# A change to a kernel

A Trainium2 kernel in raw Bass. Each change is traced through the code before it is run; then its result is given, and at the end why.

## The inputs

From the reference program:

~~~python
D_MODEL = 1024
BATCH = 1
SEQ = 1024
DEPTH = 2
DEC_BATCH = 8
DEC_SEQ = 16
PAST_LEN = 1024
CHUNK = 64
N_MIXERS = 2
N_ATT_LAYERS = (DEPTH + 1) // 2
N_MLP_LAYERS = DEPTH // 2
N_HEADS = 8
QK_NOPE_DIM = 128
QK_ROPE_DIM = 64
V_HEAD_DIM = 128
Q_LORA_RANK = 384
KV_LORA_RANK = 256
ROPE_THETA = 10000.0
Q_BLOCK = 128
SGU_CHUNK = 128
SGU_WIDTH = D_MODEL
SGU_GROUPS = 8
SGU_GROUP_DIM = SGU_WIDTH // SGU_GROUPS
D_FF = 4 * D_MODEL
EPS = 1e-6
kernel_name = 'hybrid_mla_chunkmlp_streaming_step'
_drawn_inputs = setup_inputs
def setup_inputs(seed: int = 0) -> dict:
    key = jax.random.key(seed)
    ks = iter(jax.random.split(key, 48))
    def nrm(shape, scale):
        return jax.random.normal(next(ks), shape, jnp.float32) * scale
    def gain(shape):
        return 1.0 + nrm(shape, 0.05)
    NA, NB = N_ATT_LAYERS, N_MLP_LAYERS
    return {
        'x_prompt': nrm((BATCH, SEQ, D_MODEL), 1.0),
        'x_sample': nrm((DEC_BATCH, DEC_SEQ, D_MODEL), 1.0),
        'cache_ckv': nrm((NA, DEC_BATCH, PAST_LEN, KV_LORA_RANK), 1.0),
        'cache_kpe': nrm((NA, DEC_BATCH, PAST_LEN, QK_ROPE_DIM), 1.0),
        'c_prompt': nrm((BATCH, D_MODEL), 1.0),
        'c_sample': nrm((DEC_BATCH, D_MODEL), 1.0),
        'ada_w': nrm((DEPTH, D_MODEL, 6 * D_MODEL), 0.5 * D_MODEL ** -0.5),
        'ada_b': nrm((DEPTH, 6 * D_MODEL), 0.02),
        'norm1_g': gain((DEPTH, D_MODEL)),
        'norm2_g': gain((DEPTH, D_MODEL)),
        'ffn_w1': nrm((DEPTH, D_MODEL, D_FF), D_MODEL ** -0.5),
        'ffn_w2': nrm((DEPTH, D_FF, D_MODEL), D_FF ** -0.5),
        'mla_w_in': nrm((NA, D_MODEL, Q_LORA_RANK + KV_LORA_RANK + QK_ROPE_DIM), D_MODEL ** -0.5),
        'mla_g_qa': gain((NA, Q_LORA_RANK)),
        'mla_g_kva': gain((NA, KV_LORA_RANK)),
        'mla_w_q_up': nrm((NA, Q_LORA_RANK, N_HEADS * (QK_NOPE_DIM + QK_ROPE_DIM)), Q_LORA_RANK ** -0.5),
        'mla_w_uk': nrm((NA, KV_LORA_RANK, N_HEADS, QK_NOPE_DIM), KV_LORA_RANK ** -0.5),
        'mla_w_uv': nrm((NA, KV_LORA_RANK, N_HEADS, V_HEAD_DIM), KV_LORA_RANK ** -0.5),
        'mla_g_qn': gain((NA, QK_NOPE_DIM)),
        'mla_g_qr': gain((NA, QK_ROPE_DIM)),
        'mla_g_kn': gain((NA, QK_NOPE_DIM)),
        'mla_g_kr': gain((NA, QK_ROPE_DIM)),
        'mla_w_o': nrm((NA, N_HEADS * V_HEAD_DIM, D_MODEL), (N_HEADS * V_HEAD_DIM) ** -0.5),
        'cm_w_in': nrm((NB, D_MODEL, 2 * SGU_WIDTH), D_MODEL ** -0.5),
        'cm_g_v': gain((NB, SGU_WIDTH)),
        'cm_w_s': nrm((NB, SGU_GROUPS, SGU_CHUNK, SGU_CHUNK), SGU_CHUNK ** -0.5),
        'cm_b_s': gain((NB, SGU_GROUPS, SGU_CHUNK)),
        'cm_w_o': nrm((NB, SGU_WIDTH, D_MODEL), SGU_WIDTH ** -0.5),
    }
def setup_inputs(seed=0):
    import zlib
    import numpy as np
    out = dict(_drawn_inputs(seed))
    spreads = {}
    factors = {'cache_ckv': 3.66,
     'cache_kpe': 6.95,
     'mla_g_qa': 8.0,
     'mla_g_qn': 8.0,
     'mla_g_qr': 8.0,
     'mla_g_kn': 8.0,
     'cm_b_s': 5.901}
    for name, (base, spread) in spreads.items():
        noise = np.random.default_rng([zlib.crc32(name.encode()), seed]).standard_normal(out[name].shape)
        drawn = base * np.exp(spread * noise) if base else spread * noise
        out[name] = __import__('jax').numpy.asarray(drawn.astype(out[name].dtype))
    for name, factor in factors.items():
        out[name] = (out[name] * factor).astype(out[name].dtype)
    return out
~~~

## The kernel

This version passes the check below. Parts that the changes do not touch are left out, as marked.

~~~python
from contextlib import ExitStack
import numpy as np
import concourse.bass as bass
from concourse import mybir
F32 = mybir.dt.float32
F32R = mybir.dt.float32r
BF16 = mybir.dt.bfloat16
ALU = mybir.AluOpType
ACT = mybir.ActivationFunctionType
AX = mybir.AxisListType
P = 128
D = 1024
KT = D // P
SEQ = 1024
# ... lines 15 to 17 left out
NTOK = TT * P
SAMPLE = TT - 1
# ... lines 20 to 107 left out
def latent_phase(nc, psum, io, ident, c_silu, far, cqT, ckvT, krT, ahead):
# ... lines 109 to 112 left out
    with Phase(nc, "lat") as ph:
# ... lines 114 to 172 left out
        with nc.Block() as block:
# ... lines 174 to 215 left out
            def _(pool):
# ... lines 217 to 225 left out
                def rms(t):
                    pool.wait_ge(ss_ready, t + 1)
                    c = slice(t % 2, t % 2 + 1)
# ... lines 229 to 245 left out
            def _(act):
# ... lines 247 to 276 left out
                def latT_split(t):
                    cols = slice(tiles[t] * P, (tiles[t] + 1) * P)
                    act.wait_ge(latT_raw, t + 1)
                    act.activation(cqT[0][:, :, cols], psum[:, 6, 0:QL].rearrange("p (k n) -> p k n", k=QT), ACT.Copy)
                    act.activation(ckvT[0][:, :, cols], psum[:, 7, 0:KL].rearrange("p (k n) -> p k n", k=2), ACT.Copy)
                    act.activation(krT[0][:, cols], psum[:, 7, KL:KL + P], ACT.Copy).then_inc(latT_hi_ready, 1)
# ... lines 283 to 314 left out
            def _(dve):
                step = Steps(dve, dve_step)
                def norm(t):
                    if t == 0:
                        dve.wait_ge(stab_ready, 1)
                    if t == 1:
                        dve.wait_ge(tab_ready, 2)
                    def halves(a):
                        return a.rearrange("p (a n) -> p a n", a=2)
                    scale, shift = ((psum[:, 2:4, :], psum[:, 4:6, :]) if t == 0 else
                                    (halves(scale_t[:]), halves(shift_t[:])))
                    dve.wait_ge(rstd_ready, t + 1)
                    if t >= 1:
                        dve.wait_ge(h_ready, t)
                    step.run(dve.scalar_tensor_tensor(halves(xn[:]), halves(x[:, t % 2, :]), rstd[:, t % 2:t % 2 + 1],
                                                      scale, ALU.mult, ALU.mult))
                    if t == 0:
                        dve.wait_ge(stab_ready, 2)
                    if t >= 2:
                        dve.wait_ge(hT_raw, 2 * t - 2)
                    dve.tensor_tensor(halves(h[:, t % 2, :]), halves(xn[:]), shift, ALU.add).then_inc(h_ready, 1)
# ... lines 336 to 339 left out
                def hT_split(t):
                    for half in range(2):
                        dve.wait_ge(hT_hi_ready, 2 * t + half + 1)
                        ks = slice(4 * half, 4 * half + 4)
# ... lines 344 to 366 left out
                def latT_split(t):
                    cols = slice(tiles[t] * P, (tiles[t] + 1) * P)
                    dve.wait_ge(latT_hi_ready, t + 1)
                    dve.tensor_tensor(cqT[1][:, :, cols], psum[:, 6, 0:QL].rearrange("p (k n) -> p k n", k=QT),
                                      f(cqT[0][:, :, cols]), ALU.subtract)
                    dve.tensor_tensor(ckvT[1][:, :, cols], psum[:, 7, 0:KL].rearrange("p (k n) -> p k n", k=2),
                                      f(ckvT[0][:, :, cols]), ALU.subtract)
                    dve.tensor_tensor(krT[1][:, cols], psum[:, 7, KL:KL + P], f(krT[0][:, cols]),
# ... lines 375 to 388 left out
                norm(0)
# ... lines 390 to 394 left out
                norm(1)
                norm(2)
                for slot in range(TT + 2):
# ... lines 398 to 401 left out
                    if 3 <= slot + 2 < TT:
                        norm(slot + 2)
# ... lines 404 to 475 left out
def prompt_attention_phase(nc, psum, io, ident, c_silu, cqT, ckvT, krT, ahead):
# ... lines 477 to 479 left out
    GR = T // 2
    N = 2 * 2 * GR
    GN = 2 * GR
# ... lines 483 to 489 left out
    before = [sum(len(c) for c in chunks[:n]) for n in range(N + 1)]
# ... lines 491 to 494 left out
    with Phase(nc, "patt") as ph:
# ... lines 496 to 549 left out
        ahead.outputs_stored = [(stored[0], 16 + 16 * PAIRS * GN // 2), (stored[1], 16 + 16 * PAIRS * GN // 2),
# ... lines 551 to 558 left out
        with nc.Block() as block:
            @block.sync
            def _(sp):
# ... lines 562 to 582 left out
                def pair(p, last):
# ... lines 584 to 596 left out
                    for g in range(GN):
                        j, grp = g // GR, g % GR
                        sp.wait_ge(o_ready, p * GN + (2 + g + 1))
# ... lines 600 to 659 left out
            def _(act):
# ... lines 661 to 681 left out
                def tileT(p, t):
                    b, toks = 6, slice(t * P, (t + 1) * P)
# ... lines 684 to 705 left out
                def probsT(p, n):
                    g, i = n // 2, n % 2
                    for c, (k0, k1) in enumerate(chunks[n]):
                        m = before[n] + c
                        act.wait_ge(pT_raw, p * C + (1 + m + 1))
                        act.wait_ge(pv_ready, p * GN + (g + 1))
# ... lines 712 to 714 left out
                def out(p, g):
                    act.wait_ge(pv_ready, p * GN + (2 + g + 1))
                    act.wait_ge(stored[g % 2], p * (16 * GN // 2) + 16 * (g // 2 + 1))
# ... lines 718 to 722 left out
                def pair(p, last):
# ... lines 724 to 742 left out
                    out(p, GN - 1)
# ... lines 744 to 749 left out
            def _(dve):
# ... lines 751 to 771 left out
                def tileT(p, t, step):
                    b, toks = 6, slice(t * P, (t + 1) * P)
# ... lines 774 to 807 left out
                def probsT(p, n):
                    g, i = n // 2, n % 2
                    for c, (k0, k1) in enumerate(chunks[n]):
                        m = before[n] + c
                        part = (slice(None), slice(k0, k1), slice(i * P, (i + 1) * P))
# ... lines 813 to 856 left out
            def _(pe):
# ... lines 858 to 860 left out
                def tokT(p, t):
                    b, s = 6, t % 2
                    pe.wait_ge(tokT_ready, p * T + (t + 2))
                    if t == 0:
                        pe.wait_ge(o_ready, p * GN + 2)
# ... lines 866 to 881 left out
                def mod1_step(p, i):
                    if i == 1:
                        pe.wait_ge(guest_ready, p + 1)
                    if i == 3:
                        pe.wait_ge(o_ready, p * GN + (GN - 1))
# ... lines 887 to 892 left out
                def scores(p, n):
                    j, g, i = unit(n)
                    width, toks = key_tiles(n) * P, slice((2 * g + i) * P, (2 * g + i + 1) * P)
# ... lines 896 to 900 left out
                    for c in range(0, width, 512):
                        keys = slice(c, min(c + 512, width))
# ... lines 903 to 921 left out
                def values(p, g):
                    j, s = g // GR, g % 2
                    pe.wait_ge(pT_ready, p * C + (2 + before[2 * g + 2]))
                    pe.wait_ge(o_ready, p * GN + (g + 1))
# ... lines 926 to 937 left out
                for p in range(PAIRS):
# ... lines 939 to 964 left out
                    values(p, GN - 1)
class Ahead:
# ... lines 967 to 994 left out
    def project_sample(self, pe, cqT, ckvT, psum):
        QT, toks = QL // P, slice(SAMPLE * P, NTOK)
# ... lines 997 to 1018 left out
    def project(self, pe, p, t, cqT, ckvT, psum):
        QT, b, toks = QL // P, 2 * (t % 3), slice(t * P, (t + 1) * P)
# ... lines 1021 to 1036 left out
    def load_latents(self, sp, io, b, q):
        keys = slice(q * PAST // 4, (q + 1) * PAST // 4)
        sp.dma_start(self.lT_raw[:, :, keys], io["cacheT"][b, :, :, keys]).then_inc(self.lT_in[q], 16)
    def load_positions(self, sp, io, b, q):
        keys = slice(q * PAST // 4, (q + 1) * PAST // 4)
        sp.dma_start(self.kpeT[0:DR, keys], io["kpeT"][b, :, keys]).then_inc(self.kpe_in[q], 16)
def sample_query_phase(nc, psum, io, ident, cqT, ckvT, krT, wuk, qe, qrT, s_new, ahead):
    ended = Phase.ended(ahead.semaphores())
    HW, hr = DN + DR, DR // 2
    toks = slice(SAMPLE * P, NTOK)
    with Phase(nc, "sq") as ph:
# ... lines 1048 to 1065 left out
        def heads(half):
            return slice(4 * half, 4 * half + 4)
        with nc.Block() as block:
            @block.sync
            def _(sp):
# ... lines 1071 to 1074 left out
                for stored, count in ahead.outputs_stored:
                    sp.wait_ge(stored, count)
# ... lines 1077 to 1140 left out
            def _(pe):
# ... lines 1142 to 1160 left out
                own = [slice(b * TS, (b + 1) * TS) for b in range(NB)]
# ... lines 1162 to 1169 left out
def sample_attention_phase(nc, psum, io, ident, wuk, qe, qrT, s_new, a, ahead):
# ... lines 1171 to 1176 left out
    with Phase(nc, "satt") as ph:
# ... lines 1178 to 1226 left out
        with nc.Block() as block:
# ... lines 1228 to 1275 left out
            def _(pool):
# ... lines 1277 to 1282 left out
                def tail(b, q):
                    pool.wait_ge(l_hi_ready, b * 4 + (q + 1))
                    part = (slice(None), slice(2 * q, 2 * q + 2))
# ... lines 1286 to 1310 left out
            def _(act):
                def lT_split(b, t):
# ... lines 1313 to 1315 left out
                    keys = slice(t * P, (t + 1) * P)
# ... lines 1317 to 1328 left out
                def before(b, slot):
                    if slot < 4:
                        part = (slice(None), slice(2 * slot, 2 * slot + 2))
# ... lines 1332 to 1424 left out
            def _(dve):
                def lT_split(b, t):
                    keys = slice(t * P, (t + 1) * P)
# ... lines 1428 to 1447 left out
                def tail(b, slot, step):
# ... lines 1449 to 1458 left out
                    if slot in (4, 5):
                        c = slot - 4
                        part = (slice(None), slice(4 * c, 4 * c + 4))
# ... lines 1462 to 1531 left out
            def _(pe):
                def keys(b, t):
                    k, tile = banks(t), slice(t * P, (t + 1) * P)
# ... lines 1535 to 1592 left out
                def project(t, k):
                    if t == 0:
                        pe.wait_ge(a.wo_ready, k + 1)
                    for half in range(2):
                        cols = slice(half * 512, half * 512 + 512)
                        mm = mm3(pe, psum[:, o_bank(t) + half, :], a.m_hi[t][:, k, :], a.m_lo[t][:, k, :],
                                 a.w_hi[:, a.wo_hi_at[k], cols], a.w_lo[:, k, cols], k == 0, k == KT - 1)
# ... lines 1600 to 1639 left out
GN = NTOK // 4
# ... lines 1641 to 1647 left out
A11, A12, A21, A22 = range(4)
S1, S2, S4 = range(4, 7)
S3 = A21
P1, P2, P3, P4, P5, P6, P7 = range(7)
X, Y = range(2)
HB11, HT1, HT2, HB21, HT3, HT4, HB22 = range(7)
HB12 = HT3
H_FACTORS = {P1: (A11, HB11), P2: (A12, HB21), P3: (S4, HB22), P4: (A22, HT4),
             P5: (S1, HT1), P6: (S2, HT2), P7: (S3, HT3)}
H_ORDER = (P1, P5, P6, P2, P7, P4, P3)
UNITS = 2 * len(H_ORDER)
HI0, LO0 = (HB11, HB21, HB22, HT1, HT3, HT2, HT4), (HB11, HT1, HT3, HT2, HB21, HT4, HB22)
HI1, LO1 = (HB11, HB21, HT1, HT2, HB22, HT3, HT4), (HB11, HT1, HT2, HB21, HT3, HT4, HB22)
SEEN = SEQ - 3 * GN
# ... lines 1662 to 1664 left out
FACTORS = {P1: (A11, B11), P2: (A12, B21), P3: (S4, B22), P4: (A22, T4), P5: (S1, T1), P6: (S2, T2), P7: (S3, T3)}
# ... lines 1666 to 1669 left out
C22, C11, C12, C21 = range(4)
# ... lines 1671 to 1677 left out
def pieces_done(a, par, n):
    return 16 * (n + par) + a.layer * 16 * (SLABS + par)
# ... lines 1680 to 1682 left out
def token_parts(t):
    parts, n = [], t * P
    while n < (t + 1) * P:
        block = n // GN
        end = min((t + 1) * P, (block + 1) * GN)
        parts.append((block // 2, block % 2, n - block * GN, n - t * P, end - n))
        n = end
    return parts
class Counts:
    def __init__(self, ph):
        sem, sems = ph.sem, ph.sems
        self.w1_in, self.w1_sum, self.w1_hi_ready, self.w1_ready = (
            sems("w1_in", 2), sem("w1_sum"), sem("w1_hi_ready"), sem("w1_ready"))
        self.hid_ready, self.snap, self.c21_ready = sem("hid_ready"), sem("snap"), sem("c21_ready")
        self.hid_read, self.sq_ready = sem("hid_read"), sem("sq_ready")
        self.piece_stored = [sems(f"piece_stored{par}", 2) for par in range(2)]
# ... lines 1699 to 1705 left out
class Half:
    def __init__(self, nc, ph, layer, counts):
# ... lines 1708 to 1729 left out
        shape = [P, GK, GN]
        raw_lo = [[both(f"h{g}{s}", at[g][s], shape) for s in range(7)] for g in range(2)]
        self.h_raw = [[x[0] for x in raw_lo[g]] for g in range(2)]
        self.h_lo = [[x[1] for x in raw_lo[g]] for g in range(2)]
        self.h_hi = [[sb(f"h{g}{s}_hi", kb + 4.5 * s, shape, F32R) for s in range(7)]
                     for g, kb in enumerate((hb + 31.5, wb))]
        self.w_q, self.w_qlo, self.w_r, self.w_rlo, self.w_qhi, self.w_rhi = [], [], [], [], [], []
        for u, (lo_q, lo_r, hi_q, hi_r) in enumerate((
                (lo0, 178, 162, 186), (wb + 45, wb + 53, hi1, 170),
                (hb, wb + 31.5, hb + 31.5, wb), (hb + 22.5, wb + 21, hb + 54, wb + 37.5))):
            for raw, lo, hi, name, n, kb, hi_kb in ((self.w_q, self.w_qlo, self.w_qhi, "q", 4, lo_q, hi_q),
                                                    (self.w_r, self.w_rlo, self.w_rhi, "r", 3, lo_r, hi_r)):
# ... lines 1742 to 1745 left out
        self.piece = [[sb(f"piece{par}{i}", kb, [P, 2, 2, GN]) for i, kb in enumerate(kbs)]
                      for par, kbs in enumerate(((192, 196.5), (201, 154)))]
        self.sums = {s: sb(f"sum{s}", kb, [P, PAIRS, P]) for s, kb in ((S1, 144), (S2, 176), (S4, 184))}
        self.sum8 = sb("sum8", 217.25, [P, P])
        self.snap_p1 = sb("snap_p1", wb + 59, [P, 2, GN])
        self.snap_u2 = sb("snap_u2", wb + 61.25, [P, 2, GN])
        self.snap_u3 = sb("snap_u3", 215, [P, 2, GN])
# ... lines 1753 to 1778 left out
        self.h_ready, self.hT_raw, self.hT_out = sem("h_ready"), sem("hT_raw"), sem("hT_out")
        self.pool_step = sem("pool_step")
        self.t0_ready, self.t1_ready, self.t1_pool = sem("t0_ready"), sem("t1_ready"), sem("t1_pool")
# ... lines 1782 to 1801 left out
def tokens(t):
    return slice(t * P, (t + 1) * P)
# ... lines 1804 to 1852 left out
class Pair:
    def __init__(self, a, off, m=None):
        self.layer, self.off, self.m, self.par = a.layer, off, m, off % 2
        self.first, self.last = m is None and off == 0, m is None and off == FFS - 1
    def index(self, each, n):
        fixed = each * self.off + n
        return fixed if self.m is None else self.m * (2 * each) + fixed
    def count(self, each, n=0, more=0):
        return self.index(each, n + self.layer * (FFS * each + more))
    def times(self, ahead=0):
        turn = (self.off + ahead) // 2 + self.layer * FFS // 2
        return 16 * turn if self.m is None else self.m * 16 + 16 * turn
    def piece_free(self):
        return self.times() + 16 * self.par * (self.layer + 1)
def unit_done(i, product, g):
    if i.first:
        return i.count(UNITS, 7 * g + H_ORDER.index(product) + 1)
    return i.count(UNITS, 2 * H_ORDER.index(product) + g + 1)
def hid_reads(i, n):
    return i.count(3, n if i.first else 3 + n, 3)
def c21_takes(i, n):
    return i.count(1, n if i.first else 1 + n, 1)
def mlp_stages(nc, psum, io, ident, c_silu, first):
# ... lines 1876 to 1900 left out
    with Phase(nc, "mlp") as ph, nc.Block() as block:
# ... lines 1902 to 1904 left out
        def _(sp):
# ... lines 1906 to 1926 left out
            def load_w1(a, i, ahead):
                par = (i.par + ahead) % 2
                sp.dma_start(a.w_q[par][:].rearrange("p (f s) n -> p f (s n)", f=2), w1_pairs[a.layer][i.index(1, ahead)]
                             ).then_inc(a.c.w1_in[par], 16)
            def store_piece(a, i, f):
                if f == 1:
                    sp.wait_ge(a.c.sq_ready, i.count(2, 1))
                else:
                    sp.wait_ge(a.c.sum_ready, i.count(N_SUM, 1))
                sp.dma_start(hid[i.index(2, f)], a.piece[i.par][f][:].rearrange("p a b n -> p (a b n)")
                             ).then_inc(a.c.piece_stored[i.par][f], 16)
            def store_sums(a, i):
                sp.wait_ge(a.c.sum_ready, i.count(N_SUM, N_SUM))
                for place, s in enumerate((S1, S2, S4)):
# ... lines 1941 to 1946 left out
            def load_w2(a, i, e):
                u = w2_unit(i, e)
                sp.dma_start(a.w_q[u][:].rearrange("p (f s) n -> p f (s n)", f=2), w2_pairs[a.layer][2 * (i % SLABS) + e]
                             ).then_inc(a.c.w2_in[e], 16)
            def hidden_stored(a, i):
                for par in range(2):
                    for f in range(2):
                        sp.wait_ge(a.c.piece_stored[par][f], pieces_done(a, par, i % SLABS + 1))
# ... lines 1955 to 1973 left out
            def project_steps(a):
                sp.wait_ge(a.wo_ready, KT)
                load_w1(a, Pair(a, 0), 0)
# ... lines 1977 to 1989 left out
                load_w1(a, Pair(a, 0), 1)
# ... lines 1991 to 1995 left out
            def hidden_steps(a):
                with sp.Fori(0, FFS // 2 - 1) as m:
                    for before, i in ((Pair(a, 0, m), Pair(a, 1, m)), (Pair(a, 1, m), Pair(a, 2, m))):
                        sp.wait_ge(a.c.hid_ready, i.count(UNITS))
                        load_w1(a, i, 1)
                        store_pair(a, before)
                i = Pair(a, FFS - 1)
                sp.wait_ge(a.c.hid_ready, i.count(UNITS))
                slab = SLABS * a.layer
                load_w2(a, slab, 0)
                store_pair(a, Pair(a, FFS - 2))
# ... lines 2007 to 2011 left out
                sp.wait_ge(a.c.hid_ready, i.count(UNITS, UNITS))
# ... lines 2013 to 2082 left out
            for b in range(NB):
                rows = slice(b * TS, (b + 1) * TS)
# ... lines 2085 to 2126 left out
        def _(act):
# ... lines 2128 to 2144 left out
            def take_hT(a, t):
                for half in range(2):
                    act.wait_ge(a.hT_raw, 2 * t + half + 1)
                    turned = psum[:, half, :].rearrange("p (k n) -> p k n", k=GK)
                    for grp, side, to, of, n in token_parts(t):
                        slot = (HB21, HB22)[side] if half else (HB11, HB12)[side]
                        last = act.activation(a.h_raw[grp][slot][:, :, to:to + n], turned[:, :, of:of + n], ACT.Copy)
                last.then_inc(a.hT_out, 1)
            def split_h(a, grp, slot):
                if grp == 0:
                    if slot in (HB11, HB21, HB22):
                        act.wait_ge(a.hT_out, 5)
                    else:
                        act.wait_ge(a.t0_ready, (HT1, HT3, HT2, HT4).index(slot) + 1)
                elif slot in (HB11, HB21):
                    act.wait_ge(a.hT_out, 7)
                    act.wait_ge(a.o_ready, TT)
                elif slot == HB22:
                    act.wait_ge(a.hT_out, TT)
                elif slot == HT3:
                    act.wait_ge(a.t1_pool, 2)
                else:
                    act.wait_ge(a.t1_ready, 4 + (HT1, HT2, HT4).index(slot))
                act.activation(a.h_hi[grp][slot][:], a.h_raw[grp][slot][:], ACT.Copy).then_inc(a.hi_ready[grp], 1)
            def w1_hi_q(a, i, ahead, side):
                par = (i.par + ahead) % 2
                if side == 0:
                    act.wait_ge(a.c.w1_in[par], i.times(ahead) + 16)
                else:
                    act.wait_ge(a.c.w1_sum, i.count(4, 4 * ahead + 1))
                part = slice(2 * side, 2 * side + 2)
                act.activation(a.w_qhi[par][:, part, :], a.w_q[par][:, part, :], ACT.Copy).then_inc(a.c.w1_hi_ready, 1)
            def w1_hi_r(a, i, ahead):
                par = (i.par + ahead) % 2
                act.wait_ge(a.c.w1_sum, i.count(4, 4 * ahead + 4))
                act.activation(a.w_rhi[par][:], a.w_r[par][:], ACT.Copy).then_inc(a.c.w1_hi_ready, 1)
            def take_hidden(a, i, product, grp):
                out = {P1: a.snap_p1, P6: a.snap_u2, P7: a.snap_u3}[product]
                act.wait_ge(a.c.hid_ready, unit_done(i, product, grp))
                act.activation(out[:, grp, :], psum[:, bank(product, grp), 0:GN], ACT.Copy).then_inc(a.c.snap, 1)
            def take_c21(a, i, grps):
                act.wait_ge(a.c.hid_ready, unit_done(i, P4, grps[-1]))
                if not i.first:
                    act.wait_ge(a.c.piece_stored[i.par][1], i.piece_free())
                act.activation(a.piece[i.par][1][:, grps[0]:grps[-1] + 1, X, :],
                               psum[:, bank(P4, grps[0]):bank(P4, grps[-1]) + 1, 0:GN], ACT.Copy).then_inc(a.c.c21_ready, 1)
# ... lines 2191 to 2212 left out
            def first_hidden(a):
                i = Pair(a, 0)
# ... lines 2215 to 2219 left out
                split_h(a, 1, HB21)
                take_hidden(a, i, P7, 0)
                take_hT(a, SAMPLE)
                split_h(a, 1, HT1)
                take_c21(a, i, (0,))
                split_h(a, 1, HT2)
                take_hidden(a, i, P1, 1)
                split_h(a, 1, HB22)
                split_h(a, 1, HT3)
                split_h(a, 1, HT4)
# ... lines 2230 to 2235 left out
            def w2_hi_q(a, i, e, half):
# ... lines 2237 to 2241 left out
                part = slice(2 * half, 2 * half + 2)
                act.activation(a.w_qhi[u][:, part, :], a.w_q[u][:, part, :], ACT.Copy).then_inc(a.c.w2_hi_ready, 1)
            def w2_hi_r(a, i, e):
                u, q = w2_unit(i, e), 2 * i + e
                act.wait_ge(a.c.w2_sum, 4 * q + 4)
                act.activation(a.w_rhi[u][:], a.w_r[u][:], ACT.Copy).then_inc(a.c.w2_hi_ready, 1)
# ... lines 2248 to 2262 left out
            def take(a, n, m):
                i, j = n // PAIRS, n % PAIRS
                product, c = ((P1, C11), (P6, C12), (P7, C22))[m]
                act.wait_ge(a.c.f_ready, job(n, product))
                if i % SLABS == 0 and m < 2:
                    if j == 2 and m == 0:
                        act.wait_ge(a.c.piece_stored[1][1], pieces_done(a, 1, SLABS))
                    if j == 3 and m == 0:
                        for x, par in ((a.c.piece_stored[0][0], 0), (a.c.piece_stored[0][1], 0), (a.c.piece_stored[1][0], 1)):
                            act.wait_ge(x, pieces_done(a, par, SLABS))
# ... lines 2273 to 2307 left out
            def project_steps(a, start):
                i = Pair(a, 0)
                for slot in range(start, TT):
# ... lines 2311 to 2316 left out
                    if slot == 6:
                        for part in (HB11, HB21, HB22):
                            split_h(a, 0, part)
                    if slot == 7:
                        split_h(a, 0, HT1)
                        split_h(a, 0, HT3)
# ... lines 2323 to 2325 left out
                    if slot == 8:
                        split_h(a, 0, HT2)
                        split_h(a, 0, HT4)
# ... lines 2329 to 2331 left out
                with act.Fori(0, FFS // 2 - 1) as m:
                    hidden_step(a, Pair(a, 1, m))
                    hidden_step(a, Pair(a, 2, m))
                hidden_step(a, Pair(a, FFS - 1))
# ... lines 2336 to 2444 left out
            gT_out(SAMPLE)
            project_steps(a, 1)
            output_steps(a)
        @block.gpsimd
        def _(pool):
            def rms(a, step, t):
                c = slice(t % 2, t % 2 + 1)
                pool.wait_ge(a.ss_ready, t + 1)
                step.run(pool.tensor_scalar(a.ms[:, c], a.ss[:, c], 1.0 / D, EPS, ALU.mult, ALU.add))
                if t >= 2:
                    pool.wait_ge(a.xn_ready, t - 1)
                pool.tensor_tensor(a.rstd[:, c], a.ms[:, c], a.power, ALU.pow).then_inc(a.rstd_ready, 1)
            def v_rms(t):
                c = slice(t % 2, t % 2 + 1)
                pool.wait_ge(g.vss_ready, t + 1)
                gate_step.run(pool.tensor_scalar(g.vms[:, c], g.vss[:, c], 1.0 / D, EPS, ALU.mult, ALU.add))
                if t >= 2:
                    pool.wait_ge(g.v_ready, t - 1)
                pool.tensor_tensor(g.vr[:, c], g.vms[:, c], g.power, ALU.pow).then_inc(g.vr_ready, 1)
            def w1_sums(a, i, ahead):
                par = (i.par + ahead) % 2
                q, r = a.w_q[par], a.w_r[par]
                s1, s2, s4 = (r[:, s - 4, :] for s in (S1, S2, S4))
                pool.wait_ge(a.c.w1_in[par], i.times(ahead) + 16)
                pool.tensor_tensor(q[:, S3, :], q[:, A21, :], q[:, A11, :], ALU.subtract).then_inc(a.c.w1_sum, 1)
                pool.wait_ge(a.c.w1_sum, i.count(4, 4 * ahead + 1))
                pool.tensor_tensor(s2, q[:, S3, :], q[:, A22, :], ALU.add).then_inc(a.c.w1_sum, 1)
# ... lines 2472 to 2483 stand in the diff
                part = acc_part(a, j, c)
                pool.wait_ge(a.c.taken, 3 * n + m + 1)
                if m != 1:
                    pool.wait_ge(a.c.read, read_done(n, c))
                pool.tensor_tensor(part, part, snapshot(a, n, m), ALU.add).then_inc(a.c.added, 1 if i % SLABS else 3)
            def store_tile(a, t):
                pool.wait_ge(a.x_stored[t % 2], 16 * ((TT + 1 - t % 2) // 2))
                pool.wait_ge(a.c.scaled, TT * a.layer + t + 1)
                pool.dma_start(layer_io[a.layer][1][t], a.acc[t][:], accum_op=ALU.add).then_inc(tile_stored(a, t)[0], 16)
            def project_steps(a, step, start):
                for t in range(start, TT):
# ... lines 2495 to 2503 stand in the diff
            def output_steps(a, extra=lambda j, place: None):
                for n in steps_of(a):
                    i, j = n // PAIRS, n % PAIRS
                    last = i % SLABS == LAST
                    if last:
                        extra(j, 0)
                    if i % SLABS:
                        add(a, n, 1)
                        add(a, n, 0)
                    if last:
                        extra(j, 1)
                    add(a, n, 2)
                    if last:
                        store_tile(a, 2 * j)
                        store_tile(a, 2 * j + 1)
                store_tile(a, SAMPLE)
            pool.memset(second.power, -0.5).then_inc(power_set, 1)
            pool.memset(g.power, -0.5).then_inc(power_set, 1)
            pool.wait_ge(power_set, 2)
            gate_step = Steps(pool, g.pool_step)
            step = Steps(pool, first.pool_step)
            step.base = 1
            def edge(j, place):
                if j == 3:
                    rms(g, gate_step, place)
            project_steps(first, step, 1)
            output_steps(first, edge)
# ... lines 2531 to 2549 left out
        def _(dve):
# ... lines 2551 to 2574 left out
            def norm(a, t):
                dve.wait_ge(a.rstd_ready, t + 1)
                if t == SAMPLE:
                    dve.wait_ge(a.stab_in, 32 * NB)
                dve.wait_ge(a.x_ready, t + 1)
                h = a.h[:, t % 2, :]
                dve.scalar_tensor_tensor(h, a.x[t % 2][:], a.rstd[:, t % 2:t % 2 + 1], a.scale_t[:],
                                         ALU.mult, ALU.mult).then_inc(a.xn_ready, 1)
                dve.wait_ge(a.xn_ready, t + 1)
                dve.tensor_tensor(h, h, a.shift_t[:], ALU.add).then_inc(a.h_ready, 1)
            def h_lo(a, grp, slot):
                dve.wait_ge(a.hi_ready[grp], (HI0, HI1)[grp].index(slot) + 1)
                if grp == 0:
                    dve.wait_ge(a.t0_ready, {HB11: 1, HT3: 2, HT1: 3}.get(slot, 4))
                else:
                    dve.wait_ge(a.t1_ready, {HB11: 4, HT1: 5}.get(slot, 6))
                    if slot == HB22:
                        dve.wait_ge(a.t1_pool, 2)
                dve.tensor_tensor(a.h_lo[grp][slot][:], a.h_raw[grp][slot][:], f(a.h_hi[grp][slot][:]), ALU.subtract
                                  ).then_inc(a.lo_ready[grp], 1)
            def h_sums(a):
                h = a.h_raw[0]
                dve.wait_ge(a.hT_out, 5)
                dve.tensor_tensor(h[HT1][:], h[HB12][:], h[HB11][:], ALU.subtract).then_inc(a.t0_ready, 1)
                dve.wait_ge(a.t0_ready, 1)
                dve.tensor_tensor(h[HT3][:], h[HB12][:], h[HB22][:], ALU.subtract).then_inc(a.t0_ready, 1)
                dve.tensor_tensor(h[HT2][:], h[HB22][:], h[HT1][:], ALU.subtract).then_inc(a.t0_ready, 1)
                dve.wait_ge(a.t0_ready, 3)
                dve.tensor_tensor(h[HT4][:], h[HB21][:], h[HT2][:], ALU.subtract).then_inc(a.t0_ready, 1)
            def h_sum(a, slot, part):
                h, cols = a.h_raw[1], (slice(0, SEEN), slice(SEEN, GN))[part]
                x, y = {HT1: (HB12, HB11), HT2: (HB22, HT1), HT4: (HB21, HT2)}[slot]
                dve.wait_ge(a.hT_out, SAMPLE + part)
                if slot != HT1:
# ... lines 2609 to 2614 stand in the diff
                dve.wait_ge(a.c.w1_hi_ready, i.count(3, 3 * ahead + 2))
                dve.tensor_tensor(a.w_qlo[par][:], a.w_q[par][:], f(a.w_qhi[par][:]), ALU.subtract).then_inc(a.c.w1_ready, 1)
            def w1_lo_r(a, i, ahead):
                par = (i.par + ahead) % 2
                dve.wait_ge(a.c.w1_hi_ready, i.count(3, 3 * ahead + 3))
                dve.tensor_tensor(a.w_rlo[par][:], a.w_r[par][:], f(a.w_rhi[par][:]), ALU.subtract).then_inc(a.c.w1_ready, 1)
            def read_hidden(a, i, c, grps):
                product, snap, f_, side = {C11: (P2, a.snap_p1, 0, X), C22: (P5, a.snap_u3, 1, Y),
                                           C12: (P3, a.snap_u2, 0, Y)}[c]
                if c == C11:
                    dve.wait_ge(a.c.snap, i.count(6, 3 * grps[-1] + 1 if i.first else 2))
                if c == C22:
                    dve.wait_ge(a.c.snap, i.count(6, 3 * grps[-1] + 3 if i.first else 6))
                dve.wait_ge(a.c.hid_ready, unit_done(i, product, grps[-1]))
                if not i.first:
                    dve.wait_ge(a.c.piece_stored[i.par][f_], i.piece_free())
                cols = slice(grps[0], grps[-1] + 1)
                b = bank(product, grps[0])
                dve.tensor_tensor(a.piece[i.par][f_][:, cols, side, :], psum[:, b:b + len(grps), 0:GN], snap[:, cols, :],
                                  ALU.add).then_inc(a.c.hid_read, 1)
            def square(a, i, f_):
                if f_ == 1:
                    dve.wait_ge(a.c.c21_ready, c21_takes(i, 1))
                dve.wait_ge(a.c.hid_read, hid_reads(i, 3 if f_ == 0 else 2))
                x = a.piece[i.par][f_][:]
                dve.scalar_tensor_tensor(x, x, 0.0, x, ALU.max, ALU.mult).then_inc(a.c.sq_ready, 1)
            def block_sums(a, i):
                dve.wait_ge(a.c.sq_ready, i.count(2, 2))
                dve.wait_ge(a.c.sums_stored, i.count(64, 1))
                flat = [a.piece[i.par][f_][:].rearrange("p a b n -> p (a b n)") for f_ in range(2)]
                x11, x12, x21, x22 = (flat[f_][:, 0:SEQ].rearrange("p (j s n) -> p j s n", s=2, n=P)[:, :, side, :]
                                      for side in range(2) for f_ in range(2))
                s1, s2, s4 = (a.sums[s][:] for s in (S1, S2, S4))
                dve.tensor_tensor(x21, x21, x11, ALU.subtract).then_inc(a.c.sum_ready, 1)
                dve.wait_ge(a.c.sum_ready, i.count(N_SUM, 1))
                dve.tensor_tensor(s2, x21, x22, ALU.add).then_inc(a.c.sum_ready, 1)
                dve.wait_ge(a.c.sum_ready, i.count(N_SUM, 2))
                dve.tensor_tensor(s1, s2, x11, ALU.add).then_inc(a.c.sum_ready, 1)
                dve.tensor_tensor(s4, x12, s2, ALU.subtract).then_inc(a.c.sum_ready, 1)
                dve.tensor_tensor(a.sum8[:], flat[0][:, SEQ:], flat[1][:, SEQ:], ALU.add).then_inc(a.c.sum_ready, 1)
            def finish_rows(a, i):
                square(a, i, 1)
                square(a, i, 0)
                block_sums(a, i)
            def hidden_step(a, i, before):
                both = (0, 1)
                finish_rows(a, before)
                if i.last:
                    slab, n = SLABS * a.layer, STEPS * a.layer
                    w2_sums(a, slab, 0)
                    read_hidden(a, i, C11, both)
                    w2_lo_q(a, slab, 0)
                    read_hidden(a, i, C22, both)
                    w2_lo_r(a, slab, 0)
                    w2_sums(a, slab, 1)
                    s_lo_q(a, n)
                    w2_lo_q(a, slab, 1)
                    read_hidden(a, i, C12, both)
                    s_lo_r(a, n)
                    w2_lo_r(a, slab, 1)
                    return
                read_hidden(a, i, C11, both)
                w1_lo_q(a, i, 1)
                read_hidden(a, i, C22, both)
                w1_lo_r(a, i, 1)
                read_hidden(a, i, C12, both)
# ... lines 2681 to 2705 stand in the diff
                read_hidden(a, i, C12, (1,))
            def w2_sums(a, i, e):
                u, q = w2_unit(i, e), 2 * i + e
                w, r = a.w_q[u], a.w_r[u]
                t1, t2, t4 = (r[:, s - 4, :] for s in (T1, T2, T4))
                dve.wait_ge(a.c.w2_in[e], 16 * (i + 1))
                if i % SLABS == 0 and e == 1:
                    dve.wait_ge(a.c.hid_ready, unit_done(Pair(a, FFS - 1), P6, 1))
                dve.tensor_tensor(t1, w[:, B12, :], w[:, B11, :], ALU.subtract).then_inc(a.c.w2_sum, 1)
                dve.wait_ge(a.c.w2_sum, 4 * q + 1)
                dve.tensor_tensor(w[:, T3, :], w[:, B12, :], w[:, B22, :], ALU.subtract).then_inc(a.c.w2_sum, 1)
                dve.tensor_tensor(t2, w[:, B22, :], t1, ALU.subtract).then_inc(a.c.w2_sum, 1)
                dve.wait_ge(a.c.w2_sum, 4 * q + 3)
                dve.tensor_tensor(t4, w[:, B21, :], t2, ALU.subtract).then_inc(a.c.w2_sum, 1)
            def w2_lo_q(a, i, e):
                u, q = w2_unit(i, e), 2 * i + e
                dve.wait_ge(a.c.w2_sum, 4 * q + 4)
                dve.wait_ge(a.c.w2_hi_ready, 3 * q + 2)
                dve.tensor_tensor(a.w_qlo[u][:], a.w_q[u][:], f(a.w_qhi[u][:]), ALU.subtract).then_inc(a.c.w2_ready, 1)
            def w2_lo_r(a, i, e):
                u, q = w2_unit(i, e), 2 * i + e
                dve.wait_ge(a.c.w2_hi_ready, 3 * q + 3)
                dve.tensor_tensor(a.w_rlo[u][:], a.w_r[u][:], f(a.w_rhi[u][:]), ALU.subtract).then_inc(a.c.w2_ready, 1)
            def s_lo_q(a, n):
                r = s_place(a, n)[0]
                dve.wait_ge(a.c.s_hi_ready, 2 * n + 1)
                dve.tensor_tensor(a.s_qlo[r][:], a.s_q[r][:], f(a.s_qhi[r][:]), ALU.subtract).then_inc(a.c.s_ready, 1)
# ... lines 2733 to 2739 left out
            def read(a, n, c):
                i, j = n // PAIRS, n % PAIRS
                product = {C22: P5, C11: P2, C12: P3, C21: P4}[c]
# ... lines 2743 to 2749 left out
                if fresh and c == C22 and j == 3:
                    for x, par in ((a.c.piece_stored[0][0], 0), (a.c.piece_stored[0][1], 0), (a.c.piece_stored[1][0], 1)):
                        dve.wait_ge(x, pieces_done(a, par, SLABS))
                if c == C11 and fresh:
                    dve.wait_ge(a.c.taken, 3 * n + 1)
                if c == C12 and fresh:
                    dve.wait_ge(a.c.taken, 3 * n + 2)
                if c == C12 and not fresh:
# ... lines 2758 to 2782 left out
            def output_steps(a, extra=lambda j, place: None):
                for n in steps_of(a):
# ... lines 2785 to 2793 left out
                    if fresh and j == 0:
                        square(a, Pair(a, FFS - 1), 1)
                        square(a, Pair(a, FFS - 1), 0)
                    read(a, n, C22)
                    if fresh and j == 0:
                        block_sums(a, Pair(a, FFS - 1))
                    if more:
                        s_lo_q(a, n + 1)
                    read(a, n, C11)
# ... lines 2803 to 2812 left out
                    read(a, n, C12)
# ... lines 2814 to 2827 left out
            def project_steps(a, start):
                i = Pair(a, 0)
                for slot in range(start, TT):
# ... lines 2831 to 2836 left out
                    if slot >= 1:
                        norm(a, slot - 1)
                    if slot == 6:
                        h_sums(a)
                    if slot == 7:
                        h_lo(a, 0, HB11)
                        h_lo(a, 0, HT1)
                        h_lo(a, 0, HT3)
                    if slot == 8:
                        h_lo(a, 0, HT2)
                        h_lo(a, 0, HB21)
                        w1_lo_r(a, i, 0)
                first_hidden(a)
                with dve.Fori(0, FFS // 2 - 1) as m:
                    hidden_step(a, Pair(a, 1, m), Pair(a, 0, m))
                    hidden_step(a, Pair(a, 2, m), Pair(a, 1, m))
                hidden_step(a, Pair(a, FFS - 1), Pair(a, FFS - 2))
# ... lines 2854 to 2872 left out
            def gate_hT(t):
                for half in range(2):
                    dve.wait_ge(g.hT_hi_ready, 2 * t + half + 1)
                    ks = slice(4 * half, 4 * half + 4)
# ... lines 2877 to 2934 left out
        def _(pe):
            def product_half(a, t, half):
                cols = slice(half * 512, half * 512 + 512)
                for k in range(KT):
                    if t == 0 and half == 0:
                        pe.wait_ge(a.wo_ready, k + 1)
                    mm = mm3(pe, psum[:, o_bank(t) + half, :], a.m_hi[t % 2][:, k, :], a.m_lo[t % 2][:, k, :],
                             a.w_hi[:, a.wo_hi_at[k], cols], a.w_lo[:, k, cols], k == 0, k == KT - 1)
# ... lines 2943 to 2949 left out
            def transposes(a, t):
                pe.wait_ge(a.h_ready, t + 1)
                if t >= 1:
                    pe.wait_ge(a.hT_out, t)
# ... lines 2954 to 2958 left out
            def hidden(a, i, product, grp):
                slot, h_slot = H_FACTORS[product]
                u = i.par
                if product == P1:
                    pe.wait_ge(a.c.w1_ready, i.count(2, 1))
                    if not i.first:
                        pe.wait_ge(a.c.c21_ready, c21_takes(i, 0))
                if product == P5:
                    pe.wait_ge(a.c.w1_ready, i.count(2, 2))
# ... lines 2968 to 2975 left out
                if product == P6:
                    pe.wait_ge(a.c.snap, i.count(6, step + 1))
                if product == P7:
                    pe.wait_ge(a.c.snap, i.count(6, (2 if i.first else 3) + step))
                if product == P4:
                    pe.wait_ge(a.c.snap, i.count(6, (3 if i.first else 5) + step))
                if product == P3:
                    pe.wait_ge(a.c.hid_read, i.count(3, (1, 4)[grp], 3) if i.first else hid_reads(i, 2))
                for k in range(GK):
                    mm = mm3(pe, psum[:, bank(product, grp), 0:GN], a_slot(a.w_qhi[u], a.w_rhi[u], slot, k),
                             a_slot(a.w_qlo[u], a.w_rlo[u], slot, k), a.h_hi[grp][h_slot][:, k, :], a.h_lo[grp][h_slot][:, k, :],
# ... lines 2987 to 2992 left out
            def output(a, n, product):
# ... lines 2994 to 3002 left out
                if n % STEPS == 0 and product in (P5, P2):
                    pe.wait_ge(a.c.hid_read, hid_reads(Pair(a, FFS - 1), 1 if product == P5 else 3))
# ... lines 3005 to 3020 left out
            def sample(a, i, half):
                if half == 0:
# ... lines 3023 to 3025 left out
                    else:
                        pe.wait_ge(a.c.c21_ready, c21_takes(Pair(a, FFS - 1), 1))
# ... lines 3028 to 3045 left out
            def project_steps(a, start):
# ... lines 3047 to 3051 left out
                i = Pair(a, 0)
# ... lines 3053 to 3057 left out
                with pe.Fori(0, FFS // 2 - 1) as m:
                    hidden_step(a, Pair(a, 1, m))
                    hidden_step(a, Pair(a, 2, m))
                hidden_step(a, Pair(a, FFS - 1))
# ... lines 3062 to 3076 left out
            def gate_part(t, n, k0, k1):
                part = n // 2
                cols = slice((n % 2) * 512, (n % 2) * 512 + 512)
                for k in range(k0, k1):
                    if t == 0 and n % 2 == 0:
                        pe.wait_ge(g.w_ready, part * KT + k + 1)
                    mm = mm3(pe, psum[:, z_bank(t, n), :], g.hT_hi[t % 2][:, k, :], g.hT_lo[t % 2][:, k, :],
                             g.w_hi[part][k][:, cols], g.w_lo[part][k][:, cols], k == 0, k == KT - 1)
# ... lines 3085 to 3275 left out
~~~

## The check

Each version is built for the chip and then run in the instruction-level simulator with its race detector on. The run must end, and the outputs must be finite and agree with the reference within bounds. A version can fail by a data race, a semaphore race, a deadlock, NaN or inf, wrong values, a read of memory that it has not written, or a refusal by the build. The simulator fills memory that was never written with NaN and refuses most reads of bytes that still belong to an earlier tile.

## Change 1, to the kernel above

~~~diff
--- before.py
+++ after.py
@@ -2472,12 +2472,6 @@
                 pool.wait_ge(a.c.w1_sum, i.count(4, 4 * ahead + 2))
                 pool.tensor_tensor(s1, s2, q[:, A11, :], ALU.add).then_inc(a.c.w1_sum, 1)
                 pool.tensor_tensor(s4, q[:, A12, :], s2, ALU.subtract).then_inc(a.c.w1_sum, 1)
-            def h_t3(a, part):
-                h, cols = a.h_raw[1], (slice(0, SEEN), slice(SEEN, GN))[part]
-                pool.wait_ge(a.hT_out, SAMPLE + part)
-                pool.wait_ge(a.t1_ready, (1, 4)[part])
-                pool.tensor_tensor(h[HT3][:, :, cols], h[HB12][:, :, cols], h[HB22][:, :, cols], ALU.subtract
-                                   ).then_inc(a.t1_pool, 1)
             def add(a, n, m):
                 i, j = n // PAIRS, n % PAIRS
                 c = (C11, C12, C22)[m]
@@ -2495,9 +2489,6 @@
                     rms(a, step, t)
                     if t == 3:
                         w1_sums(a, Pair(a, 0), 0)
-                h_t3(a, 0)
-                w1_sums(a, Pair(a, 0), 1)
-                h_t3(a, 1)
                 with pool.Fori(0, FFS // 2 - 1) as m:
                     w1_sums(a, Pair(a, 1, m), 1)
                     w1_sums(a, Pair(a, 2, m), 1)
@@ -2609,6 +2600,23 @@
                     dve.wait_ge(a.t1_ready, 3 * part + (HT1, HT2, HT4).index(slot))
                 dve.tensor_tensor(h[slot][:, :, cols], h[x][:, :, cols], h[y][:, :, cols], ALU.subtract
                                   ).then_inc(a.t1_ready, 1)
+            def h_t3(a, part):
+                h, cols = a.h_raw[1], (slice(0, SEEN), slice(SEEN, GN))[part]
+                dve.wait_ge(a.hT_out, SAMPLE + part)
+                dve.wait_ge(a.t1_ready, (1, 4)[part])
+                dve.tensor_tensor(h[HT3][:, :, cols], h[HB12][:, :, cols], h[HB22][:, :, cols], ALU.subtract
+                                   ).then_inc(a.t1_pool, 1)
+            def w1_sums(a, i, ahead):
+                par = (i.par + ahead) % 2
+                q, r = a.w_q[par], a.w_r[par]
+                s1, s2, s4 = (r[:, s - 4, :] for s in (S1, S2, S4))
+                dve.wait_ge(a.c.w1_in[par], i.times(ahead) + 16)
+                dve.tensor_tensor(q[:, S3, :], q[:, A21, :], q[:, A11, :], ALU.subtract).then_inc(a.c.w1_sum, 1)
+                dve.wait_ge(a.c.w1_sum, i.count(4, 4 * ahead + 1))
+                dve.tensor_tensor(s2, q[:, S3, :], q[:, A22, :], ALU.add).then_inc(a.c.w1_sum, 1)
+                dve.wait_ge(a.c.w1_sum, i.count(4, 4 * ahead + 2))
+                dve.tensor_tensor(s1, s2, q[:, A11, :], ALU.add).then_inc(a.c.w1_sum, 1)
+                dve.tensor_tensor(s4, q[:, A12, :], s2, ALU.subtract).then_inc(a.c.w1_sum, 1)
             def w1_lo_q(a, i, ahead):
                 par = (i.par + ahead) % 2
                 dve.wait_ge(a.c.w1_sum, i.count(4, 4 * ahead + 4))
@@ -2681,25 +2689,29 @@
             def first_hidden(a):
                 i = Pair(a, 0)
                 update(a, SAMPLE)
+                norm(a, SAMPLE)
+                h_lo(a, 0, HT4)
+                h_lo(a, 0, HB22)
                 for slot in (HT1, HT2, HT4):
                     h_sum(a, slot, 0)
-                norm(a, SAMPLE)
-                h_lo(a, 0, HT4)
+                    if slot == HT1:
+                        h_t3(a, 0)
                 read_hidden(a, i, C22, (0,))
-                h_lo(a, 0, HB22)
-                read_hidden(a, i, C11, (0,))
                 h_sum(a, HT1, 1)
                 h_lo(a, 1, HB11)
                 h_sum(a, HT2, 1)
                 h_lo(a, 1, HT1)
-                read_hidden(a, i, C12, (0,))
+                read_hidden(a, i, C11, (0,))
                 h_sum(a, HT4, 1)
                 h_lo(a, 1, HT2)
+                read_hidden(a, i, C12, (0,))
                 h_lo(a, 1, HB21)
+                h_t3(a, 1)
                 h_lo(a, 1, HT3)
                 h_lo(a, 1, HT4)
+                w1_sums(a, i, 1)
+                h_lo(a, 1, HB22)
                 read_hidden(a, i, C22, (1,))
-                h_lo(a, 1, HB22)
                 read_hidden(a, i, C11, (1,))
                 w1_lo_q(a, i, 1)
                 w1_lo_r(a, i, 1)
~~~

### Trace

1. The hunks, in order.
   - Pool: `h_t3` is deleted (group 1 slots HT3, HB12, HB22; `hT_out`, `t1_ready`, `t1_pool`).
   - Pool `project_steps`: `h_t3(a, 0)`, `w1_sums(a, Pair(a, 0), 1)` and `h_t3(a, 1)` are deleted. Pool's `w1_sums` for pair 0 ahead 0 and for the loop stay.
   - DVE: `h_t3` and `w1_sums` are added with the same bodies (`w_q`, `w_r`, `w1_in`, `w1_sum`).
   - DVE `first_hidden`: `norm(SAMPLE)`, both group 0 `h_lo` calls, `h_lo(a, 1, HB22)`, two `read_hidden` calls and the sums are reordered; the moved calls are inserted.

2. Shapes. TT = 9, SAMPLE = 8, `GN` = 1152/4 = 288, `SEEN` = 1024 - 864 = 160. Part 0 covers columns 0:160 and part 1 covers 160:288. The moved instructions take fp32 SBUF operands, legal on VectorE. All partitions start at 0, so inputs share a quadrant and the hang rule for different quadrants has no case.

3. `HB12 = HT3`, so `h_t3` overwrites HB12 in place. Could HT1 still be reading HB12? Part 0 stands after `h_sum(HT1, 0)`, which raises `t1_ready` to 1, and waits `(1, 4)[0]` = 1. Part 1 waits 4, the count of HT1 part 1. The increments run HT1, HT2, HT4 as 1, 2, 3, then 4, 5, 6. HT2 and HT4 read HB22, HT1, HB21, HT2, never HB12. The explicit waits also matter for the sums that read HT1 and HT2: the Trainium skill (VectorE) says the pipeline drain does not make a same-engine read-after-write safe.

4. HB22 must stay raw until both HT3 parts are read, since `both(...)` may place raw and low parts together. `h_lo(1, HB22)` waits `t1_pool` 2; DVE issues both `h_t3` calls earlier, so this is reachable. ACT's `split_h` of HT3 also waits `t1_pool` 2. Other destructions: `h_lo(1, HT1)` waits `t1_ready` 5 (HT2 part 1), `h_lo(1, HT2)` waits 6, and `h_sum(HT4, 1)` precedes it. HB21 and HT4 also wait 6. All meet issued increments.

5. Does the order of low parts still match `lo_ready`? LO0 ends HT4, HB22; the new code issues HT4, then HB22. LO1 is HB11, HT1, HT2, HB21, HT3, HT4, HB22; the new code issues exactly that. `hid_read` increments run C22, C11, C12, C22, C11, C12, as before, so P3's thresholds 1 and 4 still name C22 of groups 0 and 1.

6. Suspicion: `norm(SAMPLE)` lost `h_sum`'s `hT_out` 8, which covered the PE read of `h[:, 0]` by tile 6. Earlier norms, such as `norm(7)`, show no transpose wait; they wait `rstd_ready` and `x_ready`, and PE matmuls complete in program order. `norm(SAMPLE)` directly follows `update(SAMPLE)`, which consumes product 8. The PE interleaving and `update` are left out, so the printed lines do not prove this edge. Apart from the wait on `stab_in` in `norm`, they show no distinct treatment of the last tile either; residual risk.

7. Deadlock with ACT. After P7 of group 0, ACT takes `hT` of SAMPLE, then HT1, `take_c21((0,))`, HT2, P1 of group 1, HB22, HT3, HT4.
   - DVE's `h_sum(HT1, 1)` needs `hT_out` 9, so PE must reach P7 (unit 5), which needs `snap` 2. The transpose needs `h_ready` 9, now issued earlier.
   - `h_lo(1, HT1)` needs `hi_ready[1]` 3; ACT needs `t1_ready` 4, already issued.
   - `h_lo(1, HT2)` needs `hi_ready` 4, which follows P4 of group 0. P4 needs `snap` 3 and the low part of HT4, issued at the start.
   - `read_hidden(C11, (0,))` is later now, but no printed wait needs `hid_read` 2 before it. C12 needs unit 7, P3, which needs `hid_read` 1 and HB22's low part; both precede it.
   - HT3 and HT4 need `hi_ready` 6 and 7; ACT gets there with `t1_pool` 2 and `t1_ready` 6, plus P1 of group 1, whose operand HB11 is ready.

   No cycle shows.

8. `w1_sums(a, i, 1)` on DVE: par 1, `w1_in[1]` >= `times(1)` + 16 = 16. Could this block? The SP load is `load_w1(a, Pair(a, 0), 1)` in SP's project steps; its waits are left out. It precedes SP's hidden loop, whose first wait is 14 units. ACT's use of `w1_sum` 5 and 8 lies outside the printed span; the snapshot order puts the P6 and P7 takes of group 1 after HT4, leaving room for it there. If ACT stops there, DVE needs only `hi_ready` 7 to reach the sums, and that is already given.

9. `w1_sum` now has two incrementing engines. Pool supplies 1 to 4. DVE ran `w1_lo_r(a, i, 0)` in the project loop, whose `w1_hi_ready` 3 follows ACT's wait on `w1_sum` 4, so DVE's 5 to 8 start after Pool's four. Pool's next increment needs `w1_in[0]` 32: `Pair(a, 1, 0)` ahead 1 gives 16 + 16. SP issues that load after `hid_ready` >= 14. The last unit of group 1, P3, needs the low part of HB22 (the last of LO1) and `hid_read` 4, and DVE issues both after `w1_sums`. The Trainium skill (PSUM) states VectorE's queue is strict FIFO, so 8 precedes 9. At loop entry Pool's internal wait is 4 + 5 = 9, met only by its own increment.

10. The second pair of the first trip, `Pair(a, 2, 0)`: par 1, `w1_in[1]` >= 32, loaded after 28 units, so DVE's old contents of `w_r[1]` have been consumed. The last loop trip ends with pair FFS - 1 loaded, as before. Layer 1 offsets by 4 * FFS; totals per layer stay 4 + 4 + 4 * (FFS - 2). Both layers call the same functions.

11. Inside DVE's `w1_sums`: S3 then wait 5, s2 then wait 6, then s1 and s4. `w1_lo_q` waits 8 before overwriting raw data. `w_r[1]` is first written here, after the same `w1_in` wait and part 0 ordering that Pool had. The deleted Pool waits on `hT_out` and `t1_ready` guarded only the moved writes.

12. Weighing: no fault is shown. The riskiest item is the shared `w1_sum`, closed by placing `w1_sums` before `h_lo(a, 1, HB22)` and SP's wait on 14 units. The unprinted PE order around `norm(SAMPLE)` and the unprinted load waits leave a modest chance of a race or hang. The forecast is a pass.

Verdict before the run: it passes the check (chance of passing: 86 in 100).

### Result

The version passed the check. It also gave the right result on a Trainium2 chip.

## Why change 1 passed

A near version deadlocked:

~~~text
DeadlockException: Deadlock detected!
simulate(): machine quiescent with 15 timeline(s) still parked — deadlock:
  Core 0: DVE waits for an instruction of its own.
  The program has branches, so an instruction said to be still to come may never run.
  Core 0: DVE is stuck at I-14664 (TensorTensor, kernel
~~~

From that version to this one:

~~~diff
--- before.py
+++ after.py
@@ -2703,9 +2703,9 @@
                 h_lo(a, 1, HT1)
                 read_hidden(a, i, C11, (0,))
+                h_sum(a, HT4, 1)
                 h_lo(a, 1, HT2)
-                h_sum(a, HT4, 1)
+                read_hidden(a, i, C12, (0,))
                 h_lo(a, 1, HB21)
                 h_t3(a, 1)
-                read_hidden(a, i, C12, (0,))
                 h_lo(a, 1, HT3)
                 h_lo(a, 1, HT4)
~~~

The easiest place to break was the reordered tail of `first_hidden`. `h_lo(a, 1, HT2)` waits `dve.wait_ge(a.t1_ready, {HB11: 4, HT1: 5}.get(slot, 6))`, so for HT2 it waits for 6. `h_sum` raises `t1_ready` once per call: three calls for part 0 give 1 to 3, then HT1, HT2 and HT4 of part 1 give 4, 5 and 6. The sixth is `h_sum(a, HT4, 1)`, on the same DVE queue. HT4 is formed from `(HB21, HT2)`, so, if `both(...)` places raw and low parts together (its body is left out), that wait also keeps the raw HT2 until it has been read.

In this version `h_sum(a, HT4, 1)` stands directly before `h_lo(a, 1, HT2)`, so the wait can be met.

The near version swaps these two lines. DVE then blocks at 6 with `t1_ready` at 5, and the sixth increment lies behind the blocked instruction. That fits "DVE waits for an instruction of its own" at a TensorTensor. The message does not name the call, but every DVE line that the near version has before `h_lo(a, 1, HT2)` stands unchanged in this one, so DVE gets that far and stops there. The moved `read_hidden(a, i, C12, (0,))` waits on nothing that DVE raises later.

The rule comes from the code's counts and the message: a wait on one in-order queue cannot be met by an increment queued behind it.

The trace in hindsight. The forecast was right. Step 4 decided it: "`h_lo(1, HT2)` waits 6, and `h_sum(HT4, 1)` precedes it", the order that the near version reverses. Step 12 named the shared `w1_sum` as the riskiest item instead.



Step 6 (`update` and the PE order), step 7 (the value of `step` and the PE order) and step 8 (ACT's later lines) rested on left-out lines. In the simulator the pass settles them: no race at `norm(a, SAMPLE)`, no cycle with ACT. The chip run shows only a right result.

To carry over. When calls on one in-order engine are reordered and they wait on a semaphore that only the same engine raises, number the increments in the new order and check that each wait's target is raised by an earlier call, here `t1_ready` 6 by `h_sum(a, HT4, 1)` before `h_lo(a, 1, HT2)`.
